# A change to a kernel

A Trainium2 kernel in Tile. Each change is traced through the code before it is run; then its result is given, and at the end why.

## The inputs

From the reference program:

~~~python
D_MODEL = 1024
BATCH = 1
SEQ = 256
DEPTH = 2
HEAD_DIM = 64
BLOCK = 128
A_GROUPS = ((128, 1), (512, 4), (2048, 16))
A_HEADS = 12
A_W = A_HEADS * HEAD_DIM
B_Q_HEADS = 16
B_KV_HEADS = 2
B_WINDOW = 128
B_QW = B_Q_HEADS * HEAD_DIM
B_KVW = B_KV_HEADS * HEAD_DIM
C_HEADS = 8
C_KEY_DIM = 64
C_VAL_DIM = 128
C_CHUNK = 128
C_QK = C_HEADS * C_KEY_DIM
C_V = C_HEADS * C_VAL_DIM
N_BRANCH = 3
D_FF = 2816
ROPE_THETA = 10000.0
LN_EPS = 1e-5
ALPHA = (2.0 * DEPTH) ** 0.25
BETA = (8.0 * DEPTH) ** -0.25
IN_SPLITS = (A_W, A_W, A_W, A_W, A_W, A_W, A_W, A_W, A_W, B_QW, B_KVW, B_KVW, C_QK, C_QK, C_V, C_V, N_BRANCH * D_MODEL)
V_COLS = (2, 5, 8, 11, 14)
IN_COLS = sum(IN_SPLITS)
kernel_name = 'hybrid_dilated_swa_retention_macaron_deepnorm'
_drawn_inputs = setup_inputs
def setup_inputs(seed: int = 0) -> dict:
    key = jax.random.key(seed)
    ks = jax.random.split(key, 20)
    f32 = jnp.float32
    def nrm(k, shape, scale):
        return jax.random.normal(k, shape, f32) * scale
    x = jax.random.normal(ks[0], (BATCH, SEQ, D_MODEL), f32)
    offsets = jax.random.randint(ks[1], (BATCH, 1), 0, 4096, dtype=jnp.int32)
    positions = (jnp.arange(SEQ, dtype=jnp.int32)[None, :] + offsets).astype(jnp.int32)
    col_scale = jnp.concatenate([jnp.full((n,), BETA if i in V_COLS else 1.0, f32) for i, n in enumerate(IN_SPLITS)])
    w_in = nrm(ks[2], (DEPTH, D_MODEL, IN_COLS), D_MODEL ** -0.5) * col_scale
    gate_bias = nrm(ks[3], (DEPTH, N_BRANCH * D_MODEL), 0.02)
    attn_sinks = nrm(ks[4], (DEPTH, B_Q_HEADS), 0.5)
    w_proj_a = nrm(ks[5], (DEPTH, A_W, D_MODEL), BETA * A_W ** -0.5)
    w_proj_b = nrm(ks[6], (DEPTH, B_QW, D_MODEL), BETA * B_QW ** -0.5)
    w_proj_c = nrm(ks[7], (DEPTH, C_V, D_MODEL), BETA * C_V ** -0.5)
    w_out = nrm(ks[8], (DEPTH, D_MODEL, D_MODEL), BETA * D_MODEL ** -0.5)
    ffn1_up = nrm(ks[9], (DEPTH, D_MODEL, 2 * D_FF), D_MODEL ** -0.5)
    ffn1_down = nrm(ks[10], (DEPTH, D_FF, D_MODEL), BETA * D_FF ** -0.5)
    ffn2_up = nrm(ks[11], (DEPTH, D_MODEL, 2 * D_FF), D_MODEL ** -0.5)
    ffn2_down = nrm(ks[12], (DEPTH, D_FF, D_MODEL), BETA * D_FF ** -0.5)
    ln1_g = 1.0 + nrm(ks[13], (DEPTH, D_MODEL), 0.02)
    ln1_b = nrm(ks[14], (DEPTH, D_MODEL), 0.02)
    ln2_g = 1.0 + nrm(ks[15], (DEPTH, D_MODEL), 0.02)
    ln2_b = nrm(ks[16], (DEPTH, D_MODEL), 0.02)
    ln3_g = 1.0 + nrm(ks[17], (DEPTH, D_MODEL), 0.02)
    ln3_b = nrm(ks[18], (DEPTH, D_MODEL), 0.02)
    return {'x': x, 'positions': positions, 'w_in': w_in, 'gate_bias': gate_bias, 'attn_sinks': attn_sinks,
            'w_proj_a': w_proj_a, 'w_proj_b': w_proj_b, 'w_proj_c': w_proj_c, 'w_out': w_out,
            'ffn1_up': ffn1_up, 'ffn1_down': ffn1_down, 'ffn2_up': ffn2_up, 'ffn2_down': ffn2_down,
            'ln1_g': ln1_g, 'ln1_b': ln1_b, 'ln2_g': ln2_g, 'ln2_b': ln2_b, 'ln3_g': ln3_g, 'ln3_b': ln3_b}
def setup_inputs(seed=0):
    import zlib
    import numpy as np
    out = dict(_drawn_inputs(seed))
    spreads = {}
    factors = {'gate_bias': 64.0, 'attn_sinks': 25.19, 'w_proj_a': 4.295, 'w_proj_b': 4.003}
    for name, (base, spread) in spreads.items():
        noise = np.random.default_rng([zlib.crc32(name.encode()), seed]).standard_normal(out[name].shape)
        drawn = base * np.exp(spread * noise) if base else spread * noise
        out[name] = __import__('jax').numpy.asarray(drawn.astype(out[name].dtype))
    for name, factor in factors.items():
        out[name] = (out[name] * factor).astype(out[name].dtype)
    return out
~~~

## The kernel

This version passes the check below.

~~~python
import math
from collections import deque
from contextlib import ExitStack
import numpy as np
import concourse.bass as bass
import concourse.tile as tile
from concourse import mybir
F32 = mybir.dt.float32
F32R = mybir.dt.float32r
BF16 = mybir.dt.bfloat16
I32 = mybir.dt.int32
AF = mybir.ActivationFunctionType
OP = mybir.AluOpType
PS = bass.MemoryType.PSUM
S, D, DEPTH, DFF = 256, 1024, 2, 2816
NA, HB, HC = 12, 16, 8
ALPHA = float(np.float32((2.0 * DEPTH) ** 0.25))
EPS = float(np.float32(1e-5))
NEG = -1e30
AW = 768
OFF_QB = 9 * AW
OFF_KB = OFF_QB + 1024
OFF_CQ = OFF_KB + 256
OFF_CK = OFF_CQ + 512
OFF_CV = OFF_CK + 512
OFF_CG = OFF_CV + 1024
OFF_G = OFF_CG + 1024
NEAR_ORDER = np.concatenate([np.arange(r, 128, 4) for r in range(4)])
HEAD_ORDER = np.array([16 * (n // 32) + n % 16 + 32 * (n % 32 // 16) for n in range(64)])
SWAP = [i ^ 16 for i in range(32)]
def up_cols(j):
    return np.concatenate([np.arange(256 * j, 256 * j + 256), DFF + np.arange(256 * j, 256 * j + 256)])
def a_cols(part, s):
    return part * AW + 256 * s + np.arange(256)
def roped(cols):
    return cols.reshape(-1, 64)[:, HEAD_ORDER].reshape(-1)
def mixer_chunks():
    out = []
    for n in range(2):
        out.append(("cv", n, OFF_CV + 512 * n + np.arange(512)))
    out.append(("cq", 0, roped(OFF_CQ + np.arange(512))))
    out.append(("ck", 0, roped(OFF_CK + np.arange(512))))
    for n in range(2):
        out.append(("bq", n, roped(OFF_QB + 512 * n + np.arange(512))))
    out.append(("bkv", 0, np.concatenate([roped(OFF_KB + np.arange(128)), OFF_KB + 128 + np.arange(128), a_cols(2, 0)])))
    for n in range(2):
        out.append(("cg", n, OFF_CG + 512 * n + np.arange(512)))
    aqk = lambda s, g: out.append(("aqk", (s, g), np.concatenate([roped(a_cols(3 * g, s)), roped(a_cols(3 * g + 1, s))])))
    for s in range(3):
        for g in range(3):
            aqk(s, g)
        if s == 1:
            out.append(("av0", 0, np.concatenate([a_cols(2, 1), a_cols(2, 2)])))
        out.append(("avf", s, np.concatenate([a_cols(5, s), a_cols(8, s)])))
    return out
def k_groups(kt):
    r = kt % 4
    return ([(0, r)] if r else []) + [(k, 4) for k in range(r, kt, 4)]
def plan():
    out = []
    std = lambda n: 512 * n + np.arange(512)
    def ffn(w):
        for j in range(11):
            out.append((w + "_up", "up", j, up_cols(j), 8))
        for n in range(2):
            out.append((w + "_down", "down", n, std(n), 22))
    ffn("ffn1")
    for kind, arg, cols in mixer_chunks():
        out.append(("w_in", kind, arg, cols, 8))
    gate = lambda b, n: out.append(("w_in", "gate", (b, n), OFF_G + 1024 * b + std(n), 8))
    proj = lambda b, n, w, kt: out.append((w, "proj", (b, n), std(n), kt))
    for n in range(2):
        gate(1, n)
    for n in range(2):
        proj(1, n, "w_proj_b", 8)
    for b, w, kt in ((2, "w_proj_c", 8), (0, "w_proj_a", 6)):
        for n in range(2):
            gate(b, n)
            proj(b, n, w, kt)
    for n in range(2):
        out.append(("w_out", "out", n, std(n), 8))
    ffn("ffn2")
    return out
def unit_order():
    p = plan()
    units = [(c, k, n) for c, (_, _, _, _, kt) in enumerate(p) for k, n in k_groups(kt)]
    return p, units
def masks():
    i = np.arange(256)
    near = 128 + NEAR_ORDER[:, None] - i
    far = np.arange(128)[:, None] % 64 - i[:64]
    d = i[128:, None] - i
    ok = [(near >= 0) & (near <= 128), far >= 0, (far >= 0) & (far % 4 == 0), (d >= 0) & (d <= 127)]
    return np.ascontiguousarray(np.where(np.concatenate(ok, axis=1), 0.0, NEG).astype(np.float32))
def decay():
    f = np.float32
    h = np.arange(HC, dtype=f)
    lg = np.log1p(-np.exp2(f(-5.0) - h))
    i = np.arange(256, dtype=f)
    rel = i[None, :] - np.arange(128, dtype=f)[:, None]
    t = np.exp(lg[:, None, None] * np.maximum(rel, f(0.0)))
    t = np.where(rel >= 0, t, f(0.0)) * f(0.125)
    return np.ascontiguousarray(t.transpose(1, 0, 2)).astype(f)
class Kernel:
    PREP = 3
    STAGE = 3
    SLABS = 8
    def __init__(self, ctx, tc, a):
        self.tc, self.nc, self.a = tc, tc.nc, a
        self.ctx = ctx
        pool = lambda n, **k: ctx.enter_context(tc.tile_pool(name=n, **k))
        self.per = pool("per", bufs=1)
        self.wst = pool("wst", bufs=self.STAGE)
        self.whl = pool("whl", bufs=4)
        self.sml = pool("sml", bufs=4)
        self.acc = pool("acc", bufs=3, space=PS)
        self.pt = pool("pt", bufs=1, space=PS)
        self.p1 = pool("p1", bufs=1, space=PS)
        self.tasks, self.fresh = [[], []], []
        self.pairs = []
        self.room = {"pair": 0, "quad": 0}
        self.waiting = deque()
        self.now = 0
    def start(self, gen):
        self.fresh.append(gen)
    def queue(self, gen, kind):
        self.waiting.append((self.now + 2, gen, kind))
    def step(self, gens):
        alive = []
        for g in gens:
            try:
                next(g)
                alive.append(g)
            except StopIteration:
                pass
        return alive
    def tick(self, half):
        self.pairs = self.step(self.pairs)
        alive = self.step(self.tasks[half])
        kind = self.waiting and self.waiting[0][0] <= self.now and self.waiting[0][2]
        if kind and (half == 1 if kind == "two" else self.now >= self.room[kind]):
            g = self.waiting.popleft()[1]
            next(g)
            (alive if kind == "two" else self.pairs).append(g)
            if kind != "two":
                self.room = {k: self.now + (8 if kind == "pair" else 14) for k in self.room}
        self.tasks[half] = alive + self.fresh
        self.fresh = []
        self.now += 1
    def busy(self):
        return self.waiting or self.fresh or self.pairs or self.tasks[0] or self.tasks[1]
    def drain(self):
        while self.busy():
            self.tick(0)
            self.tick(1)
    def build_units(self):
        self.chunks, self.units = [], []
        off = 0
        for l in range(DEPTH):
            p, us = unit_order()
            base = len(self.chunks)
            for c, (w, kind, arg, cols, kt) in enumerate(p):
                self.chunks.append(dict(layer=l, gemm=w, kind=kind, arg=arg, kt=kt, left=[0, 0], ps=[None, None],
                                        idx=c))
            for c, k, n in us:
                self.units.append((base + c, k, n, off))
                off += 128 * n * 512
        for c, k, n, _ in self.units:
            self.chunks[c]["left"][0] += 1
            self.chunks[c]["left"][1] += 1
        self.dma_next = 0
        self.hi_next = self.lo_next = 0
        self.staged, self.ready = {}, {}
    def dma_until(self, u):
        while self.dma_next <= min(u, len(self.units) - 1):
            _, _, n, off = self.units[self.dma_next]
            t = self.wst.tile([128, 4, 512], F32, name="ws")
            w = self.a["w"]
            src = bass.AP(tensor=w.tensor, offset=w.offset + off, ap=[[n * 512, 128], [1, n * 512]])
            self.nc.sync.dma_start(t[:, :n].rearrange("p k n -> p (k n)"), src)
            self.staged[self.dma_next] = t
            self.dma_next += 1
    def dma_early(self, v, k):
        _, _, n, off = self.units[v]
        if k == 0:
            self.staged[v] = self.wst.tile([128, 4, 512], F32, name="ws")
            self.ready[v] = tuple(self.whl.tile([128, 4, 512], F32R, name=x) for x in ("wh", "wl"))
            self.dma_next = self.hi_next = self.lo_next = v + 1
        w = self.a["w"]
        self.nc.sync.dma_start(self.staged[v][:, k], bass.AP(tensor=w.tensor, offset=w.offset + off + 512 * k,
                                                             ap=[[n * 512, 128], [1, 512]]))
    def split_early(self, v, ks):
        for k in ks:
            self.split(*(x[:, k] for x in self.ready[v]), self.staged[v][:, k])
        if k == 3:
            self.dma_until(v + self.STAGE)
    def hi_until(self, u):
        while self.hi_next <= min(u, len(self.units) - 1):
            v = self.hi_next
            n = self.units[v][2]
            self.dma_until(v)
            wh = self.whl.tile([128, 4, 512], F32R, name="wh")
            wl = self.whl.tile([128, 4, 512], F32R, name="wl")
            self.ready[v] = (wh, wl)
            self.nc.scalar.activation(wh[:, :n], self.staged[v][:, :n], AF.Copy)
            self.hi_next += 1
    def lo_until(self, u):
        self.hi_until(u)
        while self.lo_next <= min(u, len(self.units) - 1):
            v = self.lo_next
            n = self.units[v][2]
            ws = self.staged.pop(v)
            wh, wl = self.ready[v]
            self.nc.vector.tensor_tensor(wl[:, :n], ws[:, :n], wh[:, :n].bitcast(F32), op=OP.subtract)
            self.lo_next += 1
            self.dma_until(v + self.STAGE)
    def mm_unit(self, u, t, mid=None, tick=False):
        nc = self.nc
        c, k0, n, _ = self.units[u]
        ch = self.chunks[c]
        if ch["ps"][t] is None:
            ch["ps"][t] = self.acc.tile([128, 512], F32, name="acc")
        ps = ch["ps"][t]
        wh, wl = self.ready[u]
        if k0 == 0 and t == 0:
            if ch["kind"] == "avf" and ch["arg"] == 2:
                assert self.b_done == 4
                self.queue_yT(1, 8)
            elif ch["kind"] == "proj" and ch["arg"] == (1, 1):
                self.queue_yT(2, 8)
            elif ch["kind"] == "gate" and ch["arg"] == (0, 0):
                self.drain()
                self.queue_yT(0, 6)
        ch["left"][t] -= 1
        parts = self.parts(ch, t)
        for i, (c0, c1, f) in enumerate(parts):
            for k in range(n):
                if mid and k == n // 2:
                    mid()
                pairs = f(k0 + k, wh[:, k], wl[:, k])
                for j, (a, b) in enumerate(pairs):
                    first = k0 + k == 0 and i == 0 and j == 0
                    last = ch["left"][t] == 0 and k == n - 1 and j == 2
                    nc.tensor.matmul(ps[:, c0:c1], a, b, start=first, stop=last, skip_group_check=len(parts) > 1)
        if tick:
            self.tick(t)
        if ch["left"][t] == 0:
            getattr(self, "done_" + ch["kind"])(ch, t, ps)
            ch["ps"][t] = None
    def parts(self, ch, t):
        kind = ch["kind"]
        def pairs(k):
            if kind == "down":
                return self.hT[0][:, k], self.hT[1][:, k]
            if kind in ("proj", "out"):
                hi, lo = (self.mT if kind == "out" else self.yT[ch["arg"][0]])[k // 4]
                return hi[:, k % 4], lo[:, k % 4]
            return self.xT[0][:, k], self.xT[1][:, k]
        def tokens(i, order, c0=0, c1=512):
            def f(k, wh, wl):
                h, l = (order(v, i) for v in pairs(k))
                return (l, wh[:, c0:c1]), (h, wl[:, c0:c1]), (h, wh[:, c0:c1])
            return f
        def channels(b):
            def f(k, wh, wl):
                h, l = pairs(k)
                c = slice(128 * b, 128 * b + 128)
                return (wl[:, c], h), (wh[:, c], l), (wh[:, c], h)
            return f
        nat = lambda v, i: v[:, 128 * i:128 * i + 128]
        if kind in ("cq", "ck", "bq", "aqk", "gate", "proj") or kind == "up" and ch["arg"] > 1 or kind == "bkv" and t == 0:
            return [(256 * b, 256 * b + 256, channels(2 * t + b)) for b in range(2)]
        if kind == "bkv":
            return [(256 * i, 256 * i + 256, tokens(i, nat, 256)) for i in range(2)]
        return [(0, 512, tokens(t, nat))]
    def setup(self):
        nc, a = self.nc, self.a
        self.x = [self.per.tile([128, 1024], F32, name=f"x{t}") for t in range(2)]
        self.ident = self.per.tile([128, 128], F32, name="ident")
        load = lambda t, n: nc.sync.dma_start(self.x[t][:, 512 * n:512 * n + 512],
                                              a["x"][128 * t:128 * t + 128, 512 * n:512 * n + 512])
        nc.scalar.dma_start(self.ident, a["ident"])
        load(0, 0)
        self.dma_early(0, 0)
        load(0, 1)
        for k in range(1, 4):
            self.dma_early(0, k)
        load(1, 0)
        load(1, 1)
        for v in (1, 2):
            for k in range(4):
                self.dma_early(v, k)
        self.dma_until(self.STAGE - 1)
        self.xT = [self.per.tile([128, 8, 256], F32R, name=f"xT{i}") for i in range(2)]
        self.mask = self.per.tile([128, 640], F32, name="mask")
        self.sink = self.per.tile([128, DEPTH, HB], F32, name="sink")
        self.nhalf = self.per.tile([128, 8], F32, name="nhalf")
        nc.vector.memset(self.nhalf, -0.5)
        self.cos = self.per.tile([128, 256], F32, name="cos")
        self.sin = self.per.tile([128, 256], F32, name="sin")
        self.gbias = self.per.tile([128, DEPTH, 3, 8], F32, name="gbias")
        self.st = [self.per.tile([128, 2, 6], F32, name=f"st{t}") for t in range(2)]
    def warm_up(self, n):
        if n == 6:
            self.zero = self.fp.tile([128, 512], BF16, name="zero")
            self.nc.vector.memset(self.zero, 0.0)
            self.warm = self.p1.tile([128, 512], F32, name="S", bufs=2)
        for _ in range(n):
            self.nc.tensor.matmul(self.warm, self.zero[:, :128], self.zero, start=True, stop=True)
    def late_setup(self):
        nc, a, p = self.nc, self.a, self.fp
        sk, ps = a["attn_sinks"], a["pos"]
        pos = p.tile([128, 256], I32, name="pos")
        freq = p.tile([128, 2], F32, name="freq")
        for _ in range(4):
            yield
        q = nc.sync
        q.dma_start(pos, bass.AP(tensor=ps.tensor, offset=ps.offset, ap=[[0, 128], [1, 256]]))
        q.dma_start(freq, a["freq"])
        q.dma_start(self.gbias.rearrange("p l b n -> p (l b n)"), a["gate_bias"])
        q.dma_start(self.sink, bass.AP(tensor=sk.tensor, offset=sk.offset, ap=[[0, 128], [HB, DEPTH], [1, HB]]))
        q.dma_start(self.mask, a["mask"])
        for _ in range(6):
            yield
        ang = p.tile([128, 256], F32, name="ang")
        n = p.tile([128, 256], F32, name="n")
        nc.vector.tensor_copy(n, pos)
        nc.vector.tensor_scalar(ang, n, freq[:, 0:1], None, op0=OP.mult)
        yield
        nc.vector.tensor_scalar(n, ang, float(1.0 / (2.0 * math.pi)), None, op0=OP.mult)
        nc.vector.tensor_scalar(n, n, 12582912.0, None, op0=OP.add)
        nc.vector.tensor_scalar(n, n, 12582912.0, None, op0=OP.subtract)
        yield
        rest = 2.0 * math.pi
        for bits in (7, 7, 7, 24):
            u = 2.0 ** (math.floor(math.log2(rest)) - bits + 1)
            part = round(rest / u) * u if bits == 24 else math.floor(rest / u) * u
            rest -= part
            nc.vector.scalar_tensor_tensor(ang, n, -float(part), ang, op0=OP.mult, op1=OP.add)
        yield
        lim = 3.1415925
        nc.vector.tensor_scalar(ang, ang, lim, -lim, op0=OP.min, op1=OP.max)
        nc.scalar.activation(self.sin, ang, AF.Sin, scale=freq[:, 1:2])
        nc.vector.tensor_scalar(n, ang, -1.0, None, op0=OP.mult)
        nc.vector.tensor_tensor(ang, ang, n, op=OP.max)
        yield
        nc.vector.tensor_scalar(ang, ang, -1.0, math.pi / 2.0, op0=OP.mult, op1=OP.add)
        nc.scalar.activation(self.cos, ang, AF.Sin)
        yield
    def load_gain(self, queue, which, l, tiles):
        self.g, self.b = tiles
        for t, n in ((self.g, "g"), (self.b, "b")):
            v = self.a[f"ln{which}_{n}"]
            queue.dma_start(t, bass.AP(tensor=v.tensor, offset=v.offset + l * D, ap=[[0, 128], [1, D]]))
    def split(self, hi, lo, ps):
        self.nc.scalar.activation(hi, ps, AF.Copy)
        self.nc.vector.tensor_tensor(lo, ps, hi.bitcast(F32), op=OP.subtract)
    def x_transposes(self, t, js=(0, 1)):
        nc = self.nc
        for j in js:
            pool, tag, n = ((self.pt, "T", 1), (self.p1, "S", 2))[j]
            ps = pool.tile([128, 4, 128], F32, name=tag, bufs=n)
            for k in range(4):
                c = 512 * j + 128 * k
                nc.tensor.transpose(ps[:, k], self.x[t][:, c:c + 128], self.ident)
            sl = lambda v: v[:, 4 * j:4 * j + 4, 128 * t:128 * t + 128]
            self.split(sl(self.xT[0]), sl(self.xT[1]), ps)
    def residual(self, t, n, ps, scale):
        nc = self.nc
        xs = self.x[t][:, 512 * n:512 * n + 512]
        nc.vector.scalar_tensor_tensor(xs, xs, scale, ps, op0=OP.mult, op1=OP.add)
        nc.vector.bn_stats(self.st[t][:, n], xs)
    def norm(self, t, eps):
        nc = self.nc
        mv = self.sml.tile([128, 2], F32, name="mv")
        nc.vector.bn_aggr(mv, self.st[t])
        rs = self.sml.tile([128, 1], F32, name="rs")
        nc.vector.tensor_scalar(rs, mv[:, 1:2], eps, None, op0=OP.add)
        nc.gpsimd.tensor_tensor(rs, rs, self.nhalf[:, 0:1], op=OP.pow)
        for n in range(2):
            sl = slice(512 * n, 512 * n + 512)
            xs = self.x[t][:, sl]
            nc.vector.scalar_tensor_tensor(xs, xs, mv[:, 0:1], self.g[:, sl], op0=OP.subtract, op1=OP.mult)
            nc.vector.scalar_tensor_tensor(xs, xs, rs, self.b[:, sl], op0=OP.mult, op1=OP.add)
    def done_up(self, ch, t, ps):
        nc, j = self.nc, ch["arg"]
        if j > 1:
            if t == 0:
                self.sa = self.fp.tile([128, 512], F32, name="sa", bufs=2)
                nc.scalar.activation(self.sa, ps, AF.Silu)
                return
            h = self.fp.tile([128, 2, 256], F32, name="h", bufs=2)
            nc.vector.tensor_tensor(h, self.sa, ps, op=OP.mult)
            self.split(self.hT[0][:, 2 * j:2 * j + 2], self.hT[1][:, 2 * j:2 * j + 2], h)
            return
        sa = self.fp.tile([128, 512], F32, name="sa", bufs=2)[:, :256]
        nc.scalar.activation(sa, ps[:, :256], AF.Silu)
        if t == 0:
            self.h = self.fp.tile([128, 2, 256], F32, name="h", bufs=2)
        nc.vector.tensor_tensor(self.h[:, t], sa, ps[:, 256:], op=OP.mult)
        if t == 1:
            self.start(self.h_transposes(j, self.h))
    def h_transposes(self, j, h):
        nc = self.nc
        ps = self.pt.tile([128, 2, 256], F32, name="T")
        for b in range(2):
            for t in range(2):
                nc.tensor.transpose(ps[:, b, 128 * t:128 * t + 128], h[:, t, 128 * b:128 * b + 128], self.ident)
        self.split(self.hT[0][:, 2 * j:2 * j + 2], self.hT[1][:, 2 * j:2 * j + 2], ps)
        yield
    def done_down(self, ch, t, ps):
        n = ch["arg"]
        self.residual(t, n, ps, 2.0 * ALPHA)
        if n == 1:
            self.norm(t, 4.0 * EPS)
    def rope(self, dst, ps):
        nc = self.nc
        n = ps.shape[1]
        t1, t2 = (self.mp.tile([128, 2, 256], F32, name="rt", bufs=3)[:, :n] for _ in range(2))
        trig = lambda v: v[:, None, :].to_broadcast([128, n, 256])
        nc.vector.stream_shuffle(t2, ps, SWAP)
        nc.vector.tensor_tensor(t1, ps, trig(self.cos), op=OP.mult)
        nc.vector.tensor_tensor(t2, t2, trig(self.sin), op=OP.mult)
        dst(t1, t2)
    def roped(self, half, ps, slab, order="nat"):
        dst = slab[:, 2 * half:2 * half + 2]
        ps = ps.rearrange("p (b t) -> p b t", b=2)
        def add(t1, t2):
            if order == "nat":
                self.nc.vector.tensor_tensor(dst, t1, t2, op=OP.add)
                return
            for b in range(2):
                if order == "quad":
                    v = lambda x: x[:, b].rearrange("p (a c) -> p c a", c=4)
                    d = dst[:, b].rearrange("p (c a) -> p c a", c=4)
                else:
                    v = lambda x: x[:, b].rearrange("p (t a c) -> p t c a", t=2, c=4)
                    d = dst[:, b].rearrange("p (t c a) -> p t c a", t=2, c=4)
                self.nc.vector.tensor_tensor(d, v(t1), v(t2), op=OP.add)
        self.rope(add, ps)
    def new_slab(self):
        return self.mp.tile([128, 4, 256], F32, name="slab", bufs=self.SLABS)
    def new_y(self, form="p (t c) -> p t c", n=2):
        d = dict(zip("bt" if n == 8 else "tc", (n, 2048 // n)))
        return self.mp.tile([128, 2048], F32, name="y", bufs=3).rearrange(form, **d)
    def done_aqk(self, ch, t, ps):
        s, g = ch["arg"]
        if t == 0:
            self.aqk[s, g] = self.new_slab()
        self.roped(t, ps, self.aqk[s, g], "quad" if g else "nat" if t else "near")
    def done_av0(self, ch, t, ps):
        if t == 0:
            self.vn = self.mp.tile([128, 2, 2, 256], F32, name="vn")
        self.nc.scalar.activation(self.vn[:, :, t], ps.rearrange("p (s c) -> p s c", s=2), AF.Copy)
    def done_avf(self, ch, t, ps):
        nc, s = self.nc, ch["arg"]
        if t == 0:
            self.vf[s] = self.mp.tile([128, 4, 256], F32, name="va", bufs=2)
            self.stage = self.new_slab().rearrange("p (t g) c -> p t g c", t=2)
        nc.scalar.activation(self.stage[:, t], ps.rearrange("p (g c) -> p g c", g=2), AF.Copy)
        self.start(self.restack(self.vf[s], self.stage, t))
        if t == 1:
            self.queue(self.a_quad(s), "quad")
    def restack(self, vf, stage, t):
        for r in range(4):
            for g in range(2):
                p0 = 64 * g + 32 * t
                self.nc.sync.dma_start(vf[p0:p0 + 32, r], stage[r::4, t, g])
        yield
    def done_bkv(self, ch, t, ps):
        nc = self.nc
        if t == 1:
            self.y[0] = self.new_y("p (b t) -> p b t", 8)
            nc.scalar.activation(self.y[0][:, 6:8], ps.rearrange("p (t c) -> p t c", t=2), AF.Copy)
            return
        self.kb = self.mp.tile([128, 2, 256], F32, name="kb")
        self.vb = self.mp.tile([128, 2, 128], F32, name="vb")
        def add(t1, t2):
            for n in range(2):
                r = slice(64 * n, 64 * n + 64)
                for e in range(2):
                    nc.vector.tensor_tensor(self.kb[64 * e:64 * e + 64, n], t1[r, 0], t2[r, 0], op=OP.add)
        self.rope(add, ps[:, None, :256])
        vT = self.mp.tile([128, 512], F32, name="rt", bufs=3)
        nc.scalar.activation(vT[:, :256], ps[:, 256:], AF.Copy)
        self.start(self.vb_task(vT))
    def vb_task(self, vT):
        nc = self.nc
        ps = self.pt.tile([128, 2, 128], F32, name="T")
        for t in range(2):
            nc.tensor.transpose(ps[:, t], vT[:, 128 * t:128 * t + 128], self.ident)
        nc.scalar.activation(self.vb, ps, AF.Copy)
        yield
    def probs(self):
        return self.mp.tile([128, 768], F32, name="an", bufs=2).rearrange("p (e k) -> p e k", e=2)
    def far_probs(self):
        return self.mp.tile([128, 1024], F32, name="af")
    def bank(self, name):
        pool, bufs = (self.pt, 1) if name == "T" else (self.p1, 2 if name == "S" else 1)
        return pool.tile([128, 512], F32, name=name, bufs=bufs)
    def transposes(self, groups, bank):
        nc = self.nc
        ps = self.bank(bank)
        copies, c = [], 0
        for P, lo, hi in groups:
            n = 128 * (hi - lo)
            for i in range(lo, hi):
                nc.tensor.transpose(ps[:, c + 128 * (i - lo):c + 128 * (i - lo) + 128], P[:, 128 * i:128 * i + 128], self.ident)
            copies.append((P[:, 128 * lo:128 * hi], ps[:, c:c + n]))
            c += n
        return lambda: [nc.scalar.activation(d, x, AF.Copy) for d, x in copies]
    def pair_scores(self, q, k, banks="SS"):
        Sp = [self.bank(x) for x in banks]
        for t in range(2):
            for e in range(2):
                r = slice(64 * e, 64 * e + 64)
                self.nc.tensor.matmul(Sp[e][:, 128 * t:128 + 256 * t], q[r, 128 * t:128 * t + 128],
                                      k[r, :128 * t + 128], start=True, stop=True)
        return Sp
    def masked(self, P, Sp, mask, mx):
        self.nc.vector.tensor_tensor_reduce(out=P, in0=Sp, in1=mask, op0=OP.add, op1=OP.max, scale=1.0, scalar=-3e38,
                                            accum_out=mx)
    def exp(self, P, nm, den):
        self.nc.scalar.activation(P, P, AF.Exp, bias=nm, scale=0.125, accum_out=den)
    TILES = (slice(0, 128), slice(128, 384))
    def near_max(self, Sp, b, stat):
        P = self.probs()
        mx = self.sml.tile([128, 2, 2], F32, name="mx")
        for e in range(2):
            for t in range(2):
                self.masked(P[:, e, self.TILES[t]], Sp[e][:, self.TILES[t]], self.mask[:, 128 - 128 * t:256], mx[:, t, e:e + 1])
        self.nc.vector.tensor_scalar(stat[:, 0, :, 2 * b:2 * b + 2], mx, -0.125, None, op0=OP.mult)
        return P
    def near_exp(self, P, b, stat):
        for e in range(2):
            h = 2 * b + e
            for t in range(2):
                self.exp(P[:, e, self.TILES[t]], stat[:, 0, t, h:h + 1], stat[:, 1, t, h:h + 1])
    def far_scores(self, s, Sp):
        for b in range(2):
            for rp in range(2):
                for g in range(2):
                    k = self.aqk[s, g + 1]
                    c0 = 256 * b + 128 * rp + 64 * g
                    for e in range(2):
                        for c in range(2):
                            r = slice(64 * e, 64 * e + 64)
                            tq = slice(64 * (2 * rp + c), 64 * (2 * rp + c) + 64)
                            self.nc.tensor.matmul(Sp[e][64 * c:64 * c + 64, c0:c0 + 64], k[r, b, tq], k[r, 2 + b, tq],
                                                  start=True, stop=True)
        return Sp
    FAR = [(h, rp, slice(256 * h + 128 * rp, 256 * h + 128 * rp + 128)) for h in range(4) for rp in range(2)]
    def far_max(self, Sp, stat):
        F = self.far_probs()
        mx = self.sml.tile([128, 2, 4], F32, name="fx")
        for h, rp, sl in self.FAR:
            c0 = 256 * (h // 2) + 128 * rp
            self.masked(F[:, sl], Sp[h % 2][:, c0:c0 + 128], self.mask[:, 256:384], mx[:, rp, h:h + 1])
        self.nc.vector.tensor_scalar(stat[:, 0], mx, -0.125, None, op0=OP.mult)
        return F
    def a_quad(self, s):
        nc = self.nc
        new = lambda n: self.sml.tile([128, 2, 2, 4], F32, name=n, bufs=2)
        near, far, moved, f, w = (new(n) for n in ("near", "far", "moved", "af", "aw"))
        places = [(slice(32 * r, 32 * r + 32), t, slice(64 * (r % 2) + 32 * t, 64 * (r % 2) + 32 * t + 32), r // 2)
                  for r in range(4) for t in range(2)]
        k = self.aqk[s, 0]
        def move(i):
            for rows, t, to, rp in places:
                nc.gpsimd.tensor_copy(moved[to, i, rp], near[rows, i, t])
        Sp = self.pair_scores(k[:, 0], k[:, 2])
        yield
        P = [self.near_max(Sp, 0, near)]
        yield
        self.near_exp(P[0], 0, near)
        Sp = self.pair_scores(k[:, 1], k[:, 3])
        Sf = self.far_scores(s, [self.pt.tile([128, 512], F32, name="T"), self.p1.tile([128, 512], F32, name="U")])
        yield
        P.append(self.near_max(Sp, 1, near))
        move(0)
        yield
        F = self.far_max(Sf, far)
        self.near_exp(P[1], 1, near)
        move(1)
        yield
        top = self.sml.tile([128, 2, 4], F32, name="top", bufs=2)
        nc.vector.tensor_tensor(top, moved[:, 0], far[:, 0], op=OP.min)
        for g, x in enumerate((moved, far)):
            nc.vector.tensor_tensor(f[:, g], top, x[:, 0], op=OP.subtract)
        for h, rp, sl in self.FAR:
            self.exp(F[:, sl], far[:, 0, rp, h:h + 1], far[:, 1, rp, h:h + 1])
        yield
        nc.scalar.activation(f, f, AF.Exp)
        yield
        for g, x in enumerate((moved, far)):
            nc.vector.tensor_tensor(w[:, g], f[:, g], x[:, 1], op=OP.mult)
        nc.vector.tensor_tensor(top, w[:, 0], w[:, 1], op=OP.add)
        nc.vector.reciprocal(top, top)
        for g in range(2):
            nc.vector.tensor_tensor(f[:, g], f[:, g], top, op=OP.mult)
        yield
        fn = self.sml.tile([128, 2, 4], F32, name="fn", bufs=2)
        for rows, t, to, rp in places:
            nc.scalar.activation(fn[rows, t], f[to, 0, rp], AF.Copy)
        for b in range(2):
            for e in range(2):
                for t in range(2):
                    sl = P[b][:, e, self.TILES[t]]
                    nc.scalar.activation(sl, sl, AF.Copy, scale=fn[:, t, 2 * b + e:2 * b + e + 1])
        yield
        for h, rp, sl in self.FAR:
            nc.scalar.activation(F[:, sl], F[:, sl], AF.Copy, scale=f[:, 1, rp, h:h + 1])
        yield
        x = [p.rearrange("p e k -> p (e k)") for p in P]
        a = self.transposes([(x[0], 0, 4)], "T"), self.transposes([(x[0], 4, 6), (x[1], 0, 2)], "S")
        yield
        for c in a:
            c()
        a = self.transposes([(x[1], 2, 6)], "S")
        yield
        a()
        a = self.transposes([(F, 0, 4)], "T"), self.transposes([(F, 4, 8)], "S")
        yield
        for c in a:
            c()
        yield
        U = self.a_values(s, P, F)
        yield
        nc.scalar.activation(self.y[0][:, 2 * s:2 * s + 2].rearrange("p b (a r) -> p b r a", r=4),
                             U.rearrange("p b (r a) -> p b r a", r=4), AF.Copy)
    def a_values(self, s, P, F):
        nc = self.nc
        U = self.p1.tile([128, 2, 256], F32, name="U")
        near = self.y[0][:, 6:8] if s == 0 else self.vn[:, s - 1]
        mm = lambda out, v, p, first, last: nc.tensor.matmul(out, v, p, start=first, stop=last, skip_group_check=True)
        for b in range(2):
            head = lambda e: (U[64 * e:64 * e + 64, b], slice(64 * (2 * b + e), 64 * (2 * b + e) + 64), P[b][:, e],
                              F[:, 256 * (2 * b + e):256 * (2 * b + e) + 256])
            for e in range(2):
                u, v, p, _ = head(e)
                mm(u.rearrange("p (r t a) -> p t r a", r=4, t=2), near[:, 0, v], p[:, 0:256], True, False)
            for e in range(2):
                u, v, p, _ = head(e)
                mm(u.rearrange("p (r t a) -> p t r a", r=4, t=2)[:, 1], near[:, 1, v], p[:, 256:384], False, False)
            for r in range(4):
                for e in range(2):
                    u, v, _, p = head(e)
                    mm(u[:, 64 * r:64 * r + 64], self.vf[s][:, r, v], p[:, 64 * r:64 * r + 64], False, r == 3)
        return U
    def done_bq(self, ch, t, ps):
        n = ch["arg"]
        if t == 0:
            self.bq[n] = self.new_slab()
            if n == 0:
                self.y[1] = self.new_y("p (b t) -> p b t", 8)
        self.roped(t, ps, self.bq[n])
    def b_quad(self, n, q):
        nc, l = self.nc, self.layer
        h = 8 * n + 4 * q
        Sp = [self.pair_scores(self.bq[n][:, 2 * q + b], self.kb[:, n], x) for b, x in enumerate(("SS", "TX"))]
        P = [self.probs() for _ in range(2)]
        mx, nm, den, es = ([self.sml.tile([128, 2, 2], F32, name=x) for _ in range(2)] for x in ("bmx", "bnm", "bden", "bes"))
        sk = lambda b, e: self.sink[:, l, h + 2 * b + e:h + 2 * b + e + 1]
        def top(b):
            for e in range(2):
                for t in range(2):
                    self.masked(P[b][:, e, self.TILES[t]], Sp[b][e][:, self.TILES[t]], self.mask[:, 512 - 128 * t:640],
                                mx[b][:, e, t:t + 1])
                nc.vector.tensor_scalar(mx[b][:, e], mx[b][:, e], 0.125, sk(b, e), op0=OP.mult, op1=OP.max)
            nc.vector.tensor_scalar(nm[b], mx[b], -1.0, None, op0=OP.mult)
        def exps(b):
            for e in range(2):
                for t in range(2):
                    self.exp(P[b][:, e, self.TILES[t]], nm[b][:, e, t:t + 1], den[b][:, e, t:t + 1])
                nc.scalar.activation(es[b][:, e], mx[b][:, e], AF.Exp, bias=sk(b, e), scale=-1.0)
        def total(b):
            nc.vector.tensor_tensor(den[b], den[b], es[b], op=OP.add)
            nc.vector.reciprocal(den[b], den[b])
        def scale(b):
            for e in range(2):
                for t in range(2):
                    sl = P[b][:, e, self.TILES[t]]
                    nc.scalar.activation(sl, sl, AF.Copy, scale=den[b][:, e, t:t + 1])
        yield
        stages = (top, exps, total, scale)
        for i in range(len(stages) + 1):
            for b in (1, 0):
                if 0 <= i - b < len(stages):
                    stages[i - b](b)
            yield
        x = [p.rearrange("p e k -> p (e k)") for p in P]
        a = [self.transposes(g, k) for g, k in (([(x[0], 0, 4)], "S"), ([(x[0], 4, 6), (x[1], 0, 2)], "S"), ([(x[1], 2, 6)], "T"))]
        yield
        for c in a:
            c()
        yield
        U = self.p1.tile([128, 2, 256], F32, name="U")
        v = self.vb[:, :, 64 * n:64 * n + 64]
        for i in range(2):
            for j in range(2):
                for e in range(2):
                    u = U[64 * e:64 * e + 64, i]
                    nc.tensor.matmul(u[:, 128 * j:], v[:, j], P[i][:, e, 256 * j:256 + 128 * j], start=j == 0, stop=j == 1,
                                     skip_group_check=True)
        yield
        nc.scalar.activation(self.y[1][:, 4 * n + 2 * q:4 * n + 2 * q + 2], U, AF.Copy)
        self.b_done += 1
    def done_cq(self, ch, t, ps):
        if t == 0:
            self.cqk = [self.new_slab(), None]
        self.roped(t, ps, self.cqk[0])
    def done_ck(self, ch, t, ps):
        if t == 0:
            self.cqk[1] = self.new_slab()
        self.roped(t, ps, self.cqk[1])
        if t == 1:
            self.queue(self.c_heads(), "two")
            self.dec = []
            for i in range(2):
                d = self.new_slab()
                self.nc.gpsimd.dma_start(d, self.a["decay"][:, 4 * i:4 * i + 4])
                self.dec.append(d)
    def done_cg(self, ch, t, ps):
        nc, n = self.nc, ch["arg"]
        assert self.c_done >= 4 * n + 4
        z = self.mp.tile([128, 512], F32, name="rt", bufs=3)
        nc.scalar.activation(z, ps, AF.Silu)
        y = self.y[2][:, t, 512 * n:512 * n + 512]
        nc.vector.tensor_tensor(y, y, z, op=OP.mult)
        if n == 1 and t == 1:
            for i in range(2):
                for q in range(2):
                    self.queue(self.b_quad(i, q), "pair")
    def done_cv(self, ch, t, ps):
        n = ch["arg"]
        if n == 0 and t == 0:
            self.y[2] = self.new_y()
        if t == 0:
            self.cv[n] = self.mp.tile([128, 4, 256], F32, name="va", bufs=2).rearrange("p (t a) c -> p t (a c)", t=2)
        self.nc.scalar.activation(self.cv[n][:, t], ps, AF.Copy)
    def c_heads(self):
        self.c_scores(0)
        yield
        yield
        self.c_values(0)
        yield
        self.c_stats(0)
        self.c_scores(1)
        yield
        self.c_norm(0)
        yield
        self.c_values(1)
        yield
        self.c_stats(1)
        yield
        self.c_norm(1)
        yield
    def c_scores(self, n):
        nc = self.nc
        heads = []
        for b, banks in enumerate(("SS", "TX")):
            Sp = [self.bank(x) for x in banks]
            Q, K = ([x[64 * e:64 * e + 64, 2 * n + b] for e in range(2)] for x in self.cqk)
            for e in range(2):
                nc.tensor.matmul(Sp[e][:, 0:256], K[e][:, 0:128], Q[e], start=True, stop=True)
            for e in range(2):
                nc.tensor.matmul(Sp[e][:, 256:384], K[e][:, 128:256], Q[e][:, 128:256], start=True, stop=True)
            A = self.probs()
            heads += [(A[:, e], Sp[e]) for e in range(2)]
        for h, (A, Sp) in enumerate(heads):
            dec = self.dec[n][:, h]
            nc.vector.tensor_tensor(A[:, 0:256], Sp[:, 0:256], dec, op=OP.mult)
            nc.vector.tensor_tensor(A[:, 256:384], Sp[:, 256:384], dec[:, 0:128], op=OP.mult)
        self.c_a = [A for A, _ in heads]
        self.c_r = self.y[2].rearrange("p t (h d) -> p t h d", d=128)[:, :, 4 * n:4 * n + 4]
    def c_values(self, n):
        nc = self.nc
        for b in range(2):
            U = self.bank("UX"[b]).rearrange("p (t e d) -> p t e d", t=2, e=2)
            for e in range(2):
                A = self.c_a[2 * b + e]
                v = self.cv[n][:, :, 128 * (2 * b + e):128 * (2 * b + e) + 128]
                nc.tensor.matmul(U[:, 0, e], A[:, 0:128], v[:, 0], start=True, stop=True)
                nc.tensor.matmul(U[:, 1, e], A[:, 128:256], v[:, 0], start=True, stop=False)
                nc.tensor.matmul(U[:, 1, e], A[:, 256:384], v[:, 1], start=False, stop=True)
            nc.scalar.activation(self.c_r[:, :, 2 * b:2 * b + 2], U, AF.Copy)
    def c_stats(self, n):
        nc, r = self.nc, self.c_r
        st = self.sml.tile([128, 8, 6], F32, name="cst", bufs=1)
        self.c_mv = self.sml.tile([128, 8, 2], F32, name="cmv", bufs=2)
        for i in range(8):
            nc.vector.bn_stats(st[:, i], r[:, i // 4, i % 4])
            nc.vector.bn_aggr(self.c_mv[:, i], st[:, i:i + 1])
        self.c_rs = self.sml.tile([128, 8], F32, name="crs", bufs=2)
        nc.vector.tensor_scalar(self.c_rs, self.c_mv[:, :, 1], EPS, None, op0=OP.add)
        nc.gpsimd.tensor_tensor(self.c_rs, self.c_rs, self.nhalf, op=OP.pow)
        self.c_out = r
    def c_norm(self, n):
        for i in range(8):
            r = self.c_out[:, i // 4, i % 4]
            self.nc.vector.tensor_scalar(r, r, self.c_mv[:, i, 0:1], self.c_rs[:, i:i + 1], op0=OP.subtract, op1=OP.mult)
        self.c_done = 4 * n + 4
    def pair(self):
        return tuple(self.mp.tile([128, 4, 256], F32R, name="slab", bufs=self.SLABS) for _ in range(2))
    def queue_yT(self, br, nb):
        self.yT[br] = {}
        for half in range(2):
            self.tasks[half].append(self.yT_task(br, range(2 * half, nb, 4)))
    def yT_task(self, br, blocks):
        nc = self.nc
        if br == 2:
            yield
        for b in blocks:
            if b // 4 not in self.yT[br]:
                self.yT[br][b // 4] = self.pair()
            if br == 2:
                ps = self.pt.tile([128, 2, 256], F32, name="T")
                for i in range(2):
                    for t in range(2):
                        nc.tensor.transpose(ps[:, i, 128 * t:128 * t + 128],
                                            self.y[br][:, t, 128 * (b + i):128 * (b + i) + 128], self.ident)
            else:
                ps = self.y[br][:, b:b + 2]
            hi, lo = self.yT[br][b // 4]
            self.split(hi[:, b % 4:b % 4 + 2], lo[:, b % 4:b % 4 + 2], ps)
            yield
    def done_gate(self, ch, t, ps):
        nc, (br, n) = self.nc, ch["arg"]
        if br == 1:
            if n == 0 and t == 0:
                self.m = self.mp.tile([128, 2048], F32, name="y", bufs=3).rearrange("p (n c) -> p n c", n=4)
            g = self.m[:, 2 * n + t]
        else:
            g = self.gate[n, t] = self.mp.tile([128, 512], F32, name="rt", bufs=3)
        for i in range(2):
            sl = slice(256 * i, 256 * i + 256)
            b = 4 * n + 2 * t + i
            nc.scalar.activation(g[:, sl], ps[:, sl], AF.Sigmoid, bias=self.gbias[:, ch["layer"], br, b:b + 1])
    def done_proj(self, ch, t, ps):
        nc, (br, n) = self.nc, ch["arg"]
        m = self.m[:, 2 * n + t]
        if br == 1:
            nc.vector.tensor_tensor(m, ps, m, op=OP.mult)
            return
        g = self.gate[n, t]
        nc.vector.tensor_tensor(g, ps, g, op=OP.mult)
        nc.vector.tensor_tensor(m, m, g, op=OP.add)
        if br == 0:
            if t == 0:
                self.mT.append(self.pair())
            hi, lo = self.mT[n]
            self.split(hi[:, 2 * t:2 * t + 2], lo[:, 2 * t:2 * t + 2], m.rearrange("p (b t) -> p b t", b=2))
            if n == 1 and t == 1:
                self.load_gain(self.nc.gpsimd, 2, ch["layer"], [self.mp.tile([128, 1024], F32, name="slab", bufs=self.SLABS)
                                                for _ in range(2)])
    def done_out(self, ch, t, ps):
        n = ch["arg"]
        self.residual(t, n, ps, ALPHA)
        if n == 1:
            self.norm(t, EPS)
    def open_phase(self, kind, l):
        es = ExitStack()
        if kind == "ffn":
            self.fp = es.enter_context(self.tc.tile_pool(name="ffn", bufs=1, reuse_waits="tile"))
            self.hT = [self.fp.tile([128, 22, 256], F32R, name=f"hT{i}") for i in range(2)]
        else:
            self.mp = es.enter_context(self.tc.tile_pool(name="mix", bufs=1, reuse_waits="tile"))
            self.layer = l
            self.aqk, self.vf, self.y, self.bq = {}, {}, {}, {}
            self.b_p, self.cv, self.yT, self.gate = {}, {}, {}, {}
            self.b_done = 0
            self.mT = []
        return es
    def run(self):
        self.build_units()
        self.setup()
        W = 3
        which = {"ffn1": 1, "mix": 2, "ffn2": 3}
        phases = []
        for u, (c, _, _, _) in enumerate(self.units):
            ph = (self.chunks[c]["layer"], self.phase_name(c))
            if not phases or phases[-1][0] != ph:
                phases.append([ph, u, u])
            phases[-1][2] = u + 1
        for i, ((l, name), s, e) in enumerate(phases):
            es = self.open_phase("mix" if name == "mix" else "ffn", l)
            if i == 0:
                first = s + 1
                self.warm_up(6)
                for j in range(2):
                    self.x_transposes(0, (j,))
                    if j == 0:
                        self.warm_up(3)
                    self.split_early(0, (2 * j, 2 * j + 1))
                self.mm_unit(0, 0, lambda: (self.x_transposes(1), self.split_early(1, range(4))))
                self.mm_unit(0, 1)
                self.split_early(2, range(4))
                self.lo_until(W)
                self.start(self.late_setup())
            else:
                first = s + W
                for u in (s, s + 1):
                    self.mm_unit(u, 0)
                self.mm_unit(s + 2, 0, lambda: (self.x_transposes(1), self.hi_until(s + W)))
                self.lo_until(s + W)
                for j in range(W):
                    self.mm_unit(s + j, 1, tick=True)
                    self.lo_until(s + W + j)
                    self.hi_until(s + W + j + 1)
            for u in range(first, e - W):
                if u == s + 8 and name != "mix":
                    self.load_gain(self.nc.sync, which[name], l, [self.fp.tile([128, 1024], F32, name=f"gain{j}") for j in range(2)])
                self.mm_unit(u, 0, tick=True)
                self.hi_until(u + 3)
                self.mm_unit(u, 1, tick=True)
                self.lo_until(u + 3)
            self.drain()
            for u in range(e - W, e):
                self.mm_unit(u, 0)
                if u == e - 2:
                    self.lo_until(e)
            for j in range(W):
                if j == W - 1:
                    self.lo_until(e + 1)
                    if i + 1 < len(phases):
                        self.x_transposes(0)
                    self.lo_until(e + 2)
                self.mm_unit(e - W + j, 1)
            es.close()
        for t in range(2):
            for n in range(2):
                sl = slice(512 * n, 512 * n + 512)
                self.nc.sync.dma_start(self.a["out"][0, 128 * t:128 * t + 128, sl], self.x[t][:, sl])
    def phase_name(self, c):
        g = self.chunks[c]["gemm"]
        return g[:4] if g.startswith("ffn") else "mix"
def build(tc, a):
    with ExitStack() as ctx:
        k = Kernel(ctx, tc, a)
        ctx.enter_context(tc.manual_schedule())
        k.run()
def host_arrays(inputs):
    f = np.float32
    get = lambda n: np.asarray(inputs[n])
    w = []
    for l in range(DEPTH):
        p, us = unit_order()
        mats = {g: get({"ffn1_up": "ffn1_up", "ffn1_down": "ffn1_down"}.get(g, g))[l] for g in {c[0] for c in p}}
        for c, k, n in us:
            g, _, _, cols, _ = p[c]
            u = mats[g][128 * k:128 * (k + n)][:, cols]
            w.append(np.ascontiguousarray(u.reshape(n, 128, 512).transpose(1, 0, 2)).reshape(-1))
    pos = get("positions").astype(np.int32).reshape(S)
    arrays = {
        "x": np.ascontiguousarray(get("x").reshape(S, D)),
        "w": np.concatenate(w),
        "pos": np.ascontiguousarray(pos),
        "freq": freq(),
        "gate_bias": np.ascontiguousarray(get("gate_bias").reshape(DEPTH * 24, 128).T),
        "mask": masks(),
        "decay": decay(),
        "ident": np.eye(128, dtype=f),
    }
    for n in ("attn_sinks", "ln1_g", "ln1_b", "ln2_g", "ln2_b", "ln3_g", "ln3_b"):
        arrays[n] = np.ascontiguousarray(get(n))
    return arrays
def freq():
    inv = np.power(np.float32(10000.0), -np.arange(32, dtype=np.float32) / np.float32(32)).astype(np.float32)
    c = HEAD_ORDER[np.arange(128) % 64]
    return np.ascontiguousarray(np.stack([inv[c % 32], np.where(c < 32, -1.0, 1.0)], axis=1).astype(np.float32))
def kernel(**inputs):
    import concourse.bacc as _bacc
    from concourse.bass_utils import run_bass_kernel_spmd as _run
    nc = _bacc.Bacc("TRN2", target_bir_lowering=False, num_devices=1)
    arrays, aps = {}, {}
    for name, v in host_arrays(inputs).items():
        arrays[f"in_{name}_dram"] = v
        aps[name] = nc.dram_tensor(f"in_{name}_dram", v.shape, mybir.dt.from_np(v.dtype), kind="ExternalInput").ap()
    aps["out"] = nc.dram_tensor("out_0_dram", (1, S, D), F32, kind="ExternalOutput").ap()
    with tile.TileContext(nc) as tc:
        build(tc, aps)
    r = _run(nc, [arrays], core_ids=[0])
    return r.results[0]["out_0_dram"]
~~~

## The check

Each version is built for the chip and then run in the instruction-level simulator with its race detector on. The run must end, and the outputs must be finite and agree with the reference within bounds. A version can fail by a data race, a semaphore race, a deadlock, NaN or inf, wrong values, a read of memory that it has not written, or a refusal by the build. The simulator fills memory that was never written with NaN and refuses most reads of bytes that still belong to an earlier tile. Tile gives a tile its slot at its first write; tiles of one tag take their slots in the order in which the code first writes them, while other ready work may be reordered; a deadlock over slots is found when the kernel is built.

## Change 1, to the kernel above

~~~diff
--- before.py
+++ after.py
@@ -143,7 +143,7 @@
             next(g)
             (alive if kind == "two" else self.pairs).append(g)
             if kind != "two":
-                self.room = {k: self.now + (8 if kind == "pair" else 14) for k in self.room}
+                self.room = {k: self.now + (8 if kind == "pair" else 12) for k in self.room}
         self.tasks[half] = alive + self.fresh
         self.fresh = []
         self.now += 1
@@ -574,7 +574,7 @@
         yield
         self.near_exp(P[0], 0, near)
         Sp = self.pair_scores(k[:, 1], k[:, 3])
-        Sf = self.far_scores(s, [self.pt.tile([128, 512], F32, name="T"), self.p1.tile([128, 512], F32, name="U")])
+        Sf = self.far_scores(s, [self.bank(x) for x in "TX"])
         yield
         P.append(self.near_max(Sp, 1, near))
         move(0)
@@ -612,14 +612,8 @@
             nc.scalar.activation(F[:, sl], F[:, sl], AF.Copy, scale=f[:, 1, rp, h:h + 1])
         yield
         x = [p.rearrange("p e k -> p (e k)") for p in P]
-        a = self.transposes([(x[0], 0, 4)], "T"), self.transposes([(x[0], 4, 6), (x[1], 0, 2)], "S")
-        yield
-        for c in a:
-            c()
-        a = self.transposes([(x[1], 2, 6)], "S")
-        yield
-        a()
-        a = self.transposes([(F, 0, 4)], "T"), self.transposes([(F, 4, 8)], "S")
+        a = [self.transposes(g, k) for g, k in (([(x[0], 0, 4)], "T"), ([(x[0], 4, 6), (x[1], 0, 2)], "S"), ([(x[1], 2, 6)], "S"),
+                                                ([(F, 0, 4)], "X"), ([(F, 4, 8)], "U"))]
         yield
         for c in a:
             c()
@@ -808,8 +802,6 @@
             self.tasks[half].append(self.yT_task(br, range(2 * half, nb, 4)))
     def yT_task(self, br, blocks):
         nc = self.nc
-        if br == 2:
-            yield
         for b in blocks:
             if b // 4 not in self.yT[br]:
                 self.yT[br][b // 4] = self.pair()
~~~

### Trace

1. The hunks, in order.
- `tick`: `room` after a quad goes from 14 to 12 ticks. It touches the launch times of `a_quad`.
- `a_quad`, scores: `Sf` moves from tags "T" and "U" to "T" and "X", through `self.bank`.
- `a_quad`, transposes: three batches (T+S, S, T+S) become one batch over T, S, S, X, U, with two fewer yields.
- `yT_task`: the leading yield for `br == 2` goes. It touches tag "T" and tag "slab".

2. PSUM space. `acc` has 3 banks, `pt` has T = 1, and `p1` has S = 2, U = 1, X = 1, which makes 8 of 8. X already exists through `b_quad` and `c_scores`, so no bank is added. `bank` returns `[128, 512]` F32, the same shape as the old `Sf` tiles, with the same `bufs` per tag.

3. Timeline. Let M be the tick of the last unit of `cg` 1, t = 1. `done_cg` runs after that tick with `now` = M+1, so the four `b_quad`s become ready at M+3. With a room of 8 they launch at M+3, M+11, M+19 and M+27, and room becomes M+35. A kt = 8 chunk is two units, which is four ticks. So `avf` 0 is M+13..16, `avf` 1 is M+33..36 (after `av0`), `aqk` (2,·) is M+37..48 and `avf` 2 is M+49..52. Then gate(1,0) starts at M+53, gate(1,1) at M+57, proj(1,0) at M+61 and proj(1,1) at M+65. Quads launch at M+35, M+47 and M+59; `a_quad(2)` is ready at M+55, so room decides. Before the change they launched at M+35, M+49 and M+63.

4. Steps of the new `a_quad`: 0 scores SS; 1 `near_max`; 2 scores SS plus T, X; 3 `near_max`; 4 `far_max`; 5 top and exps; 6 exp f; 7 weights; 8 fn and scaling of P; 9 scaling of F; 10 transposes; 11 copies; 12 `a_values`; 13 output copy. T and X are held in steps 2–4 and 10–11. S is held in 0–1, 2–3 and 10–11. U is held in 10–11 and 12–13.

5. Does the removed yield put a `yT_task` use of T inside a quad's hold? That would hang. With T at one buffer, the task's `nc.tensor.transpose` would wait for the quad's read, while the task's own `self.split` read would precede that read on ScalarE or VectorE, in the written order that `tc.manual_schedule()` fixes. `queue_yT(2, 8)` runs at proj(1,1), just before tick M+65. Half 0 takes blocks 0 and 4 at M+65 and M+67; half 1 takes blocks 2 and 6 at M+66 and M+68. Quad 2 holds T at M+61..63 and M+69..70. The uses fit exactly between. At M+69 `tick` steps `self.pairs` first, so T is written by the quad, and the half 0 task then only reaches its end. Half 1 likewise ends at M+70.

6. The same check on the old times shows why the yield was there. Quad 2 launched at M+63 and held T at M+65..67, so an immediate task at M+65 would have collided. With a room of 12 that hold has moved to M+61..63. The first and third hunks shift the quads far enough for the fourth.

7. Consecutive quads. At M+47 quad 0 is in step 12 and quad 1 in step 0. `tick` steps old pairs before the launch, so `a_values` writes U and the new `pair_scores` then writes S, S. Quad 0's S tiles were read at M+46. At M+48 U is copied out and quad 1 does `near_max`. Quad 1 takes T and X at M+49, both free since M+46. Quad 1 to quad 2 has the same distance of 12. The last `b_quad`, launched at M+27, reads its S and T transposes at M+34 and writes U at M+35, before quad 0 is launched in that tick; its U copy is at M+36. Its X was last read in `top`, near M+29. Nothing crosses.

8. SBUF tags with few buffers. Tag "an" has 2: quad 0's P is last read by `a_values` at M+47, and quad 1's first `probs` write is at M+48, later in code order. Tag "af" in `mp` has 1: F is last read at M+47, and quad 1's `far_max` writes at M+51. The small tiles `near`, `far`, `moved`, `f`, `w`, `top` and `fn` have 2 buffers each and at most two quads overlap. "va" has 2: `vf[2]` is first written by the restack at about M+52, after `a_values(0)` at M+47 released `vf[0]`.

9. Slabs, 8 slots. Around M+49 `aqk` (1,·) takes 3 and `aqk` (2,·) takes 3; the first pair of `yT[1]` makes 8. Quad 1's step 2 at M+49 is the last read of `aqk` (1,·), before that pair is written. At M+51 come the second pair and `stage`, so 3 + 4 + 1 = 8. `aqk` (2,·) is last read at M+61. The `yT[2]` pairs come at M+65 and M+67: 4 of `yT[1]` plus 4 make 8, with `stage` long restacked. `yT[0]` starts after the drain, when proj(1,1) has released `yT[1]`.

10. Inside the new batch, do in-place copies destroy an input? `transposes` runs all PE writes at once and returns closures; `for c in a: c()` runs after the yield. Columns cover `x[0]` 0..6, `x[1]` 0..6 and F 0..8 once each, and each group fits 512 columns. The two S tiles use both S slots. The copies then write P and F back, and `a_values` reads them a step later; its U tile is first written after the copy of the `(F, 4, 8)` tile. No cycle forms.

11. Row tiles in `far_scores`: e = 0 and e = 1 contract over partitions 0–63 and 64–127 and write `Sp[0]` and `Sp[1]`, which are T and X. Different row tiles still have different banks, so the warning about row tiles in one bank does not apply. The column halves c use separate quadrants.

12. Inputs at the earlier launches: quad 1 at M+47 needs `vf[1]` (from M+33..37), `vn` (M+32) and `aqk` (1,·), all earlier. Quad 2 needs `avf` 2 at M+52. `y[2]` is complete at M, long before M+65. The assertion `self.b_done == 4` is tested before M+49, and the last `b_quad` ends at M+36. The drain before gate(0,0) at M+85 finds quad 2 finished at M+72.

13. Forecast: the riskiest access is `yT_task`'s T write at M+65 without its delay. It is closed by the 12-tick room, which places quad 2's `far_max` at M+63 and its next T write at M+69. The layer-relative times repeat in both layers. No fault was found, so a pass is expected; the remaining doubt is the exact tick count.

Verdict before the run: it passes the check (chance of passing: 91 in 100).

### Result

The version passed the check. It also gave the right result on a Trainium2 chip.

## Why change 1 passed

A near version deadlocked:

~~~text
DeadlockException: Deadlock detected!
Tile T_5710 (needed by I-5711, InstMatmult from kernel.py::814) is waiting for a slot of tag 'T' (without tag= or offset=, a tile's tag is its name) of pool 'pt' (bufs=1); all of that tag's slots are held by T_5683.
Tile ws_5759 (needed by I-5760, InstDMACopy from kernel.py::180) is waiting for a slot of tag 'ws' (without tag= or offset=, a tile's tag is its name) of pool 'wst' (bufs=3); all of that tag's slots are held by ws_5496, ws_5559, ws_5656.
If the tiles on a line above must be live at the same time, raise bufs= for their tag or give some of them another tag.
  line 974, in kernel: with tile.TileContext(nc) as tc:
~~~

From that version to this one:

~~~diff
--- before.py
+++ after.py
@@ -803,6 +803,4 @@
     def yT_task(self, br, blocks):
         nc = self.nc
-        if br == 2:
-            yield
         for b in blocks:
             if b // 4 not in self.yT[br]:
~~~

The tightest place is tag "T", one buffer, shared by `a_quad` and `yT_task(2, ...)`. Let M be the tick of the last `cg` unit. `self.now + (8 if kind == "pair" else 12)` launches the third quad at M+59, so it holds T at M+61 to M+63 and M+69 to M+70. `queue_yT(2, 8)` runs before tick M+65, and without a leading yield the four blocks transpose at M+65, M+66, M+67 and M+68, inside the gap.

The near version differs only by `if br == 2:` and its `yield`. That moves the blocks to M+67 to M+70. At M+69 `self.pairs` is stepped first, so the quad writes T; block 4 then asks for T before the quad's copies at M+70. Its own `self.split` activation stands ahead of those copies on ScalarE, whose written order `tc.manual_schedule()` fixes. Neither can go on.

The message reports this shape: T_5710, needed by a matmul instruction, waits while T_5683 holds the only slot of 'T'. Line 814, counted from `def yT_task` at line 803 in the diff, is that task's `nc.tensor.transpose`. The message does not name block 4 or the quad, but the 26 numbers between T_5683 and T_5710 match the quad's 20 transposes, its four further bank tiles and the two slab tiles of block 4. The waiting 'ws' tile is likely a consequence. The rule comes from the message: when all of a tag's slots are held, one must be freed before the next tile gets one.

The trace in hindsight. Step 5 decided it, with step 4's hold times; step 6 shows that the old delay suited the old launch at M+63. Step 6 wrongly credits the third hunk too: it changes nothing before a quad's step 10, so the holds of T at M+61 to M+63 and from M+69 follow from the first hunk alone. The two runs agree with the tick count that step 13 doubted, without measuring it.

Two steps misplace the restack, which `start` puts in `fresh` and a later tick first runs. Step 8, "first written by the restack at about M+52": `done_avf` follows tick M+51, tick M+52 files the task under half 1, and it runs at M+54. Step 12, "`vf[1]` (from M+33..37)": the two restacks run at M+38 and M+39. Both still come after the release at M+47 or before the read at M+59, respectively, so the conclusions stand. The other counts hold.

To carry over. When a change moves the launch times of generators that share a one-buffer PSUM tag, tabulate each one's write and last-read ticks. A delay that separated them under the old spacing can make them collide under the new one.
